# A change to a kernel

A Trainium2 kernel in raw Bass. Each change is traced through the code before it is run; then its result is given, and at the end why.

## The inputs

From the reference program:

~~~python
D_MODEL = 1024
BATCH = 1
SEQ = 512
DEPTH = 1
N_META = 16
BLOCK_Q = 128
A_HEADS = 8
A_HEAD_DIM = 64
A_WIDTH = A_HEADS * A_HEAD_DIM
IDX_HEADS = 8
IDX_DIM = 64
TOPK_MAX = 256
B_HEADS = 8
B_NOPE = 64
B_ROPE = 32
B_V = 64
B_WIDTH = B_HEADS * B_V
Q_LORA = 256
KV_LORA = 128
ROPE_THETA = 10000.0
REL_BUCKETS = 32
REL_MAX_DIST = 128
D_MIX = A_WIDTH + B_WIDTH
IN_SPLITS = (
    A_WIDTH,
    A_WIDTH,
    A_WIDTH,
    A_WIDTH,
    IDX_HEADS * IDX_DIM,
    IDX_DIM,
    IDX_HEADS,
    Q_LORA,
    KV_LORA,
    B_ROPE,
    B_WIDTH,
)
D_IN = sum(IN_SPLITS)
IN_OFFSETS = tuple(int(v) for v in np.cumsum(IN_SPLITS)[:-1])
ALPHA = (2.0 * DEPTH) ** 0.25
BETA = (8.0 * DEPTH) ** -0.25
LN_EPS = 1e-5
RMS_EPS = 1e-6
NEG = float(np.finfo(np.float32).min)
kernel_name = "hymba_dsa_mla_deepnorm"
_drawn_inputs = setup_inputs
def setup_inputs(seed: int = 0) -> dict:
    key = jax.random.key(seed)
    ks = jax.random.split(key, 16)
    f32 = jnp.float32
    nrm = lambda k, shape: jax.random.normal(k, shape, dtype=f32)
    return {
        "x": nrm(ks[0], (BATCH, SEQ, D_MODEL)),
        "meta_tokens": nrm(ks[1], (N_META, D_MODEL)),
        "ln_emb_g": 1.0 + 0.02 * nrm(ks[2], (D_MODEL,)),
        "ln_emb_b": 0.02 * nrm(ks[3], (D_MODEL,)),
        "w_in": nrm(ks[4], (DEPTH, D_MODEL, D_IN)) * D_MODEL ** -0.5,
        "w_uq": nrm(ks[5], (DEPTH, Q_LORA, B_HEADS * (B_NOPE + B_ROPE))) * Q_LORA ** -0.5,
        "q_norm_g": 1.0 + 0.02 * nrm(ks[6], (DEPTH, Q_LORA)),
        "w_ukv": nrm(ks[7], (DEPTH, KV_LORA, B_HEADS * (B_NOPE + B_V))) * KV_LORA ** -0.5,
        "kv_norm_g": 1.0 + 0.02 * nrm(ks[8], (DEPTH, KV_LORA)),
        "rel_bias": 0.2 * nrm(ks[9], (REL_BUCKETS, A_HEADS)),
        "w_out": nrm(ks[10], (DEPTH, D_MIX, D_MODEL)) * (D_MIX ** -0.5) * BETA,
        "ln_post_g": 1.0 + 0.02 * nrm(ks[11], (DEPTH, D_MODEL)),
        "ln_post_b": 0.02 * nrm(ks[12], (DEPTH, D_MODEL)),
    }
def setup_inputs(seed=0):
    import zlib
    import numpy as np
    out = dict(_drawn_inputs(seed))
    spreads = {}
    factors = {'ln_emb_g': 2.732,
     'ln_emb_b': 2.824,
     'q_norm_g': 8.0,
     'kv_norm_g': 8.0,
     'rel_bias': 8.0,
     'ln_post_g': 2.829,
     'ln_post_b': 2.887}
    for name, (base, spread) in spreads.items():
        noise = np.random.default_rng([zlib.crc32(name.encode()), seed]).standard_normal(out[name].shape)
        drawn = base * np.exp(spread * noise) if base else spread * noise
        out[name] = __import__('jax').numpy.asarray(drawn.astype(out[name].dtype))
    for name, factor in factors.items():
        out[name] = (out[name] * factor).astype(out[name].dtype)
    return out
~~~

## The kernel

This version passes the check below. Parts that the changes do not touch are left out, as marked.

~~~python
import math
from contextlib import ExitStack
import concourse.bass as bass
import concourse.mybir as mybir
import numpy as np
F32 = mybir.dt.float32
F32R = mybir.dt.float32r
BF16 = mybir.dt.bfloat16
ALU = mybir.AluOpType
ACT = mybir.ActivationFunctionType
AX_X = mybir.AxisListType.X
P = 128
D = 1024
DC = D // P
META = 16
NQ = 512
T = META + NQ
# ... lines 18 to 24 stand in the diff
ROPE = 32
QL = 256
KVL = 128
# ... lines 28 to 30 left out
BUCKETS = 32
# ... lines 32 to 34 left out
SCALE_A = HD ** -0.5
SCALE_B = (HD + ROPE) ** -0.5
# ... lines 37 to 40 left out
QA, KA, VA, GA, QI, KI, WI, CQ, CKV, KPE, GB = 0, 512, 1024, 1536, 2048, 2560, 2624, 2632, 2888, 3016, 3048
CHUNKS = [(128 * j, min(128, T - 128 * j)) for j in range(5)]
NK = [META + 128 * (i + 1) for i in range(QT)]
POFF = [0, 144, 416, 816]
PW = 1344
SOFF = [800, 0, 1024, 272]
UNITS = [[3, 1, 0], [2]]
CO = [0, 512, 912, 1184, 1328]
IOFF = [896, 1024, 512, 0]
IW = 1280
# ... lines 51 to 63 stand in the diff
SLOT, PREV = [], []
_pos, _owner = 0, {}
for _b in BLOCKS:
    if _b in WIDE and _pos % 2:
        _pos += 1
    if _b in EXTRA:
        SLOT.append(RING + EXTRA.index(_b))
        PREV.append(None)
        continue
    SLOT.append(_pos % RING)
# ... lines 74 to 83 stand in the diff
    order, loaded = [], [0]
    def need(block, extra=0):
        while loaded[0] < len(BLOCKS) and (loaded[0] <= NB[block] or extra):
            prev = PREV[loaded[0]]
            if (prev is not None and ("J",) + last_reader(prev) not in order
                    or BLOCKS[loaded[0]] in EXTRA and ("S", 2 * HEADS - 1) not in order):
                assert loaded[0] > NB[block], (block, BLOCKS[prev])
                break
            extra -= loaded[0] > NB[block]
# ... lines 93 to 122 stand in the diff
            job("qi", h // 2 + 2)
    for c in range(3, DC):
# ... lines 125 to 138 left out
    va = [(g, t) for g in range(2) for t in range(5)]
# ... lines 140 to 207 left out
    order.append(("LNC", QT - 1))
    return order
# ... lines 210 to 223 stand in the diff
LAST_JOB = [NJ[last_reader(_b)] for _b in range(len(BLOCKS))]
LAST_IN_JOB = max(n for n, j in enumerate(JOBS) if j[0] != "out")
TOPK_OPS = 2 * QT
def build(nc, x, meta, ln_emb_g, ln_emb_b, rel_bias, ln_post_g, ln_post_b, weights, gains, onehot, cos_t,
          sin_t, out):
    vec_dram = nc.dram_tensor("bias_vector", (HEADS, VECW), F32, kind="Internal").ap()
    bias_dram = nc.dram_tensor("bias_by_distance", (HEADS, P, VECW), F32, kind="Internal").ap()
    ctx = ExitStack()
    with ctx:
        def sb(name, shape, dt=F32, into=None):
            return (into or ctx).enter_context(nc.sbuf_tensor(name, shape, dt))
        def sem(name):
            return ctx.enter_context(nc.semaphore(name))
        res = sb("res", [P, QT, D])
        hh = sb("hh", [P, DC, T], F32R)
        hl = sb("hl", [P, DC, T], F32R)
        raw = sb("raw", [P, RAW, DC, P])
        wh = sb("wh", [P, DC, RING * P], F32R)
        wl = sb("wl", [P, DC, RING * P], F32R)
        pr = sb("pr", [P, 2, PW])
        pt = sb("pt", [P, 2, PW])
        mix = sb("mix", [P, DC, NQ])
# ... lines 246 to 249 left out
        ident = sb("ident", [P, P])
        identb = sb("identb", [P, P], BF16)
        causal = sb("causal", [P, 144], BF16)
        tmp = sb("tmp", [P, 2, NQ])
        wi = sb("wi", [P, QT, HEADS])
        top8 = sb("top8", [P, QT, 8])
        st = sb("st", [P, 5, 2, 6])
# ... lines 257 to 264 stand in the diff
        rden = sb("rden", [P, 2, 4])
        gain = sb("gain", [P, 2 * DC + 3])
        gcol, bcol = gain[:, 0:DC], gain[:, DC:2 * DC]
        qg, kvg = gain[:, 2 * DC:2 * DC + 2], gain[:, 2 * DC + 2:2 * DC + 3]
        rb = sb("rb", [BUCKETS, HEADS])
        wit = sb("wit", [HEADS, NQ])
        eps_ln = sb("eps_ln", [P, 1])
        eps_rms = sb("eps_rms", [P, 1])
        with ExitStack() as latent:
            k_b = sb("k_b", [96, 2, T], into=latent)
            q_b = sb("q_b", [96, 2, NQ], into=latent)
            cqh = sb("cqh", [P, 2, NQ], F32R, latent)
            cql = sb("cql", [P, 2, NQ], F32R, latent)
            ckh = sb("ckh", [P, T], F32R, latent)
            ckl = sb("ckl", [P, T], F32R, latent)
            qpe = sb("qpe", [P, 2, NQ], into=latent)
            cos_sb = sb("cos_sb", [P, T], into=latent)
            sin_sb = sb("sin_sb", [P, T], into=latent)
# ... lines 283 to 286 left out
        bias = sb("bias", [P, HEADS, T], into=sparse)
        ks = sb("ks", [P, 2, 2, T], F32R, sparse)
        pad = sb("pad", [P, 1152], into=sparse)
        with ExitStack() as index:
# ... lines 291 to 297 stand in the diff
        oh_sb = iw[0:BUCKETS, 0:VECW]
        vec_sb = mix[0:HEADS, 0:2, :].rearrange("p a n -> p (a n)")[:, 0:VECW]
        ps_s = ctx.enter_context(nc.psum_tensor("ps_s", [P, 1536], F32))
        ps_t = ctx.enter_context(nc.psum_tensor("ps_t", [P, 1024], F32))
        ps_o = ctx.enter_context(nc.psum_tensor("ps_o", [P, 512], F32))
        ps_j = ctx.enter_context(nc.psum_tensor("ps_j", [P, 2, 512], F32))
# ... lines 304 to 308 left out
        raw_in = [sem(f"raw_in{s}") for s in range(RAW)]
        vec_out = sem("vec_out")
# ... lines 311 to 314 left out
        y_out = sem("y_out")
        made = sem("made")
# ... lines 317 to 322 stand in the diff
        stats = sem("stats")
        root = sem("root")
        xn_done = sem("xn_done")
        x_t = sem("x_t")
        h_aff = sem("h_aff")
        h_high = sem("h_high")
        h_high_act = sem("h_high_act")
# ... lines 330 to 332 left out
        h_low = sem("h_low")
        meta_s = sem("meta_s")
        vec_mm = sem("vec_mm")
        vec_cp = sem("vec_cp")
        job_mm = sem("job_mm")
# ... lines 338 to 345 stand in the diff
        wi_cp = sem("wi_cp")
        i_mm = sem("i_mm")
# ... lines 348 to 363 left out
        ln_s = sem("ln_s")
        y_done = sem("y_done")
# ... lines 366 to 379 stand in the diff
        def ring_of(high, b):
            buf, slot = (wh if high else wl), SLOT[b]
            if slot >= RING:
                buf, slot = (wxh if high else wxl), slot - RING
            return cells(buf[:, :, slot * P:slot * P + P], b)
        def low_made(eng, b):
            eng.wait_ge(w_low, LOW_BY_DVE[:b + 1].count(False))
            if any(LOW_BY_DVE[:b + 1]):
                eng.wait_ge(w_low_dve, LOW_BY_DVE[:b + 1].count(True))
        def slot_free(eng, b):
            if PREV[b] is not None:
# ... lines 391 to 398 stand in the diff
        def high_part(act, b):
            act.wait_ge(raw_in[b % RAW], 16 * (b // RAW + 1))
            slot_free(act, b)
            act.activation(ring_of(True, b), raw_of(b), ACT.Copy).then_inc(w_high, 1)
# ... lines 403 to 409 left out
        def k_free(act, n):
            if n:
                act.wait_ge(s_mm, 2 * (HEADS + 2 * n))
            else:
# ... lines 414 to 420 stand in the diff
        def _(sp):
            sp.dma_start(x_meta, meta).then_inc(x_in[4], 16)
# ... lines 423 to 427 left out
            for b in range(len(BLOCKS)):
                if b >= RAW:
                    low_made(sp, b - RAW)
                sp.dma_start(raw_of(b), cells(weights[b], b)).then_inc(raw_in[b % RAW], 16)
# ... lines 432 to 440 stand in the diff
                    sp.dma_start(emb_b, ln_emb_b.partition_broadcast(P)).then_inc(emb_in, 16)
            sp.wait_ge(t_mm, 6 * HEADS)
# ... lines 443 to 450 left out
        def _(pool):
            pool.memset(ident[:, :], 0.0).then_inc(made, 1)
# ... lines 453 to 459 stand in the diff
            pool.affine_select(out=identb[:, :], in_=identb[:, :], compare_op=ALU.not_equal, fill=1.0, base=0,
                               pattern=[[-1, P]], channel_multiplier=1).then_inc(made, 1)
# ... lines 462 to 497 left out
        def _(act):
# ... lines 499 to 501 left out
            for n in range(6):
# ... lines 503 to 506 left out
                if n:
                    t, r = TILES[n - 1]
                    src = x_meta if t == 4 else res[:, t, :]
                    act.wait_ge(shift, 2 * n)
# ... lines 511 to 536 stand in the diff
                    j = NJ[kind, n, m]
                    bank = ps_j[:, j % 2, :]
# ... lines 539 to 553 stand in the diff
                            act.activation(qs[0:HD, n % 2, e, :], bank[HD * e:HD * e + HD, :], ACT.Copy,
                                           scale=SCALE_A).then_inc(job_act, 1)
# ... lines 556 to 561 stand in the diff
                        act.activation(v_b[0:r, m, :], bank[0:r, :], ACT.Copy).then_inc(job_act, 1)
                    elif kind == "qn":
# ... lines 564 to 588 left out
                elif stage == "BIAS":
                    act.wait_ge(rep_out, 16)
# ... lines 591 to 615 stand in the diff
                elif stage == "I":
                    h = arg[0]
                    if h == 2:
                        act.dma_start(bias_dram.rearrange("h p k -> p h k"),
                                      bass.AP(vec_dram.tensor, 0, [[0, P], [VECW, HEADS], [1, VECW]])).then_inc(rep_out, 16)
                    for u in range(3):
# ... lines 622 to 629 stand in the diff
                elif stage == "X":
# ... lines 631 to 676 left out
        def _(dve):
# ... lines 678 to 704 left out
            dve.tensor_tensor(mt, mt, bcol[:, :].unsqueeze(2).broadcast_to((P, DC, META)), ALU.add).then_inc(meta_s, 1)
            dve.wait_ge(meta_s, 2)
# ... lines 707 to 724 stand in the diff
                    j = NJ[kind, n, m]
# ... lines 726 to 743 stand in the diff
                                              ki[HD * v:HD * v + HD, v, s].bitcast(F32),
                                              ALU.subtract).then_inc(job_dve, 1)
# ... lines 746 to 777 left out
                    elif kind == "out":
# ... lines 779 to 781 left out
                        if n < 4:
                            dve.scalar_tensor_tensor(out=y, in0=y, scalar=ALPHA, in1=bank[:, 0:256], op0=ALU.mult,
                                                     op1=ALU.add).then_inc(job_dve, 1)
# ... lines 785 to 820 stand in the diff
                        dve.wait_ge(wi_cp, 1)
                        dve.wait_ge(made, 10)
# ... lines 823 to 913 left out
                elif stage == "LNB":
                    t = arg[0]
                    dve.wait_ge(job_dve, BY_DVE[NJ["out", 7, t] + 1])
# ... lines 917 to 923 stand in the diff
                                             in1=rstd[:, t:t + 1], op0=ALU.mult, op1=ALU.mult).then_inc(shift, 1)
# ... lines 925 to 933 left out
        def _(pe):
            pe.wait_ge(made, 2)
            pe.wait_ge(xn_done, 1)
            for c in range(DC):
                last = pe.transpose(ps_t[:, c * META:(c + 1) * META], x_meta[:, c * P:(c + 1) * P],
                                    ident[0:META, 0:META])
            last.then_inc(x_t, 1)
# ... lines 941 to 952 stand in the diff
            pe.wait_ge(made, 10)
            pe.wait_ge(meta_s, 4)
            def passes(dst, weights, states, rows, flip=False, ready=None, part=(True, True)):
                (wa, wb), (ha, hb) = weights, states
                n, count = 0, 3 * len(rows)
                for r in rows:
                    if ready:
                        ready(r)
                    for w, h in ((wa, ha), (wa, hb), (wb, ha)):
                        a, b = (h(r), w(r)) if flip else (w(r), h(r))
                        last = pe.matmul(dst, a, b, start=n == 0 and part[0], stop=n == count - 1 and part[1])
                        n += 1
                return last
            def both(high, low_, f):
                return (lambda r: f(high, r)), (lambda r: f(low_, r))
            def output_part(n, m, start, end):
# ... lines 969 to 976 left out
                return passes(dst, both(high, low_, lambda x, i: x[:, 2 * i:2 * i + 2, s:s + P]),
                              both(hh, hl, lambda x, i: x[:, base + i, m * P:m * P + P]), range(start, end),
                              flip=True, ready=ready if n in (0, 4, 5) and m == 0 else None, part=(start == 0, end == 4))
            for stage, *arg in ORDER:
# ... lines 981 to 987 stand in the diff
                    output_part(n, 0, 0, 3)
                elif stage == "J":
                    kind, n, m = arg
                    j = NJ[kind, n, m]
# ... lines 992 to 1019 stand in the diff
                        if kind == "qpe" and n == 0 and m == 0:
                            pe.wait_ge(low_act, 2)
# ... lines 1022 to 1028 left out
                    elif kind == "uv":
                        t0, r = CHUNKS[m]
                        if m == 0:
                            pe.wait_ge(low_act, 3)
                            pe.wait_ge(low_dve, 3)
                        last = passes(bank[0:r, :].rearrange("p (a n) -> p a n", a=4),
# ... lines 1035 to 1054 stand in the diff
                    last.then_inc(wi_mm, 1)
# ... lines 1056 to 1066 stand in the diff
                        pe.wait_ge(job_dve, BY_DVE[n])
                    for u, tiles in enumerate([[3], [2, 0], [1]]):
# ... lines 1069 to 1077 left out
                elif stage == "S":
# ... lines 1079 to 1081 left out
                    if g < HEADS and e == 0:
                        n = NJ["kn", p, 1] + 1
                        pe.wait_ge(job_act, BY_ACT[n])
# ... lines 1085 to 1091 stand in the diff
                        pe.wait_ge(job_dve, BY_DVE[n])
                        if p == 0:
                            pe.wait_ge(masked, QT + 1)
                    for u, tiles in enumerate(UNITS):
# ... lines 1096 to 1118 left out
                        last.then_inc(s_mm, 1)
                elif stage == "TP":
# ... lines 1121 to 1130 stand in the diff
                    last.then_inc(t_mm, 1)
                    if g:
# ... lines 1133 to 1168 left out
def weight_blocks(w_in, w_uq, w_ukv, w_out):
    got = np.zeros((len(BLOCKS), P, DC, P), np.float32)
    win = w_in[0].reshape(DC, P, -1).transpose(1, 0, 2)
    wout = w_out[0].reshape(DC, P, -1).transpose(1, 0, 2)
    wuq = w_uq[0].reshape(2, P, HEADS, HD + ROPE).transpose(1, 0, 2, 3)
# ... lines 1174 to 1183 stand in the diff
                got[b, :, 2 * g:2 * g + 2] = pe.reshape(P, 2, P)
                got[b, :, 4 + 2 * g:6 + 2 * g] = pe[..., swap].reshape(P, 2, P)
        elif kind in ("uv", "uqk"):
            if kind == "uv":
                got[b, :, 0:4] = wukv[:, :, HD:].reshape(P, 4, P)
            for p, (block, row) in enumerate(UP):
# ... lines 1190 to 1197 stand in the diff
        else:
            first = {"cq": CQ + n * P, "ckv": CKV, "qi": QI + n * P, "va": VA + n * P, "qa": QA + n * P,
# ... lines 1200 to 1203 left out
    half = BUCKETS // 2
# ... lines 1205 to 1232 left out
~~~

## The check

Each version is built for the chip and then run in the instruction-level simulator with its race detector on. The run must end, and the outputs must be finite and agree with the reference within bounds. A version can fail by a data race, a semaphore race, a deadlock, NaN or inf, wrong values, a read of memory that it has not written, or a refusal by the build. The simulator fills memory that was never written with NaN and refuses most reads of bytes that still belong to an earlier tile. The race detector takes semaphore waits and drains, with what follows from them, as order. Queue order serves between TensorE's matmuls and transposes, except in the row-tile case below; on another engine it does not order a compute instruction's write after an earlier compute instruction's read, whatever the distance. It also counts as data races, when nothing orders them, two engines on one PSUM bank and 32-partition quadrant, reads included; two matmuls from different row tiles of one tiling mode into one bank and quadrant; and two Pool instructions in which different Q7 cores both read or both write the same 16 partitions, the cores being counted from each operand's start partition. A wait on an engine's compute instruction covers its earlier compute instructions. Most reads of SBUF or PSUM bytes last written under another tensor's name are refused, padding included.

## Change 1, to the kernel above

~~~diff
--- before.py
+++ after.py
@@ -18,7 +18,6 @@
 QT = NQ // P
 TILES = [(4, META), (0, P), (1, P), (2, P), (3, P)]
 CUT = (512, 512, 512, 320)
-HIGH_BY_DVE = (2, 4, 6)
 HEADS = 8
 HD = 64
 PAIRS = HEADS // 2
@@ -51,13 +50,13 @@
 VECW = 656
 RING = 4
 RAW = 3
-BLOCKS = ([("cq", 0), ("cq", 1), ("ckv", 0), ("kpe", 0), ("ki", 0)] + [("qi", p) for p in range(PAIRS)]
+BLOCKS = ([("cq", 0), ("cq", 1), ("ckv", 0), ("kk", 0)] + [("qi", p) for p in range(PAIRS)]
           + [("gate", c) for c in range(DC)] + [("uqpe", 0), ("uv", 0), ("uqk", 1)])
 BLOCKS += [("va", 0), ("va", 1), ("va", 2), ("va", 3), ("uqk", 3)]
 for _p in range(PAIRS):
     BLOCKS += [("qa", _p), ("ka", _p)]
 BLOCKS += [("out", g) for g in range(8)]
-WIDE = {("cq", 0), ("ckv", 0), ("va", 0), ("va", 2)}
+WIDE = {("va", 0), ("va", 2)}
 EXTRA = [("out", 4), ("out", 5)]
 NB = {b: n for n, b in enumerate(BLOCKS)}
 UP = [(("uv", 0), 4), (("uqk", 1), 0), (("uqk", 1), 3), (("uqk", 3), 0)]
@@ -74,10 +73,11 @@
     PREV.append(_owner.get(_pos % RING))
     _owner[_pos % RING] = len(SLOT) - 1
     _pos += 1
-LOW_BY_DVE = [b in (("out", 0), ("out", 2), ("out", 4)) for b in BLOCKS]
+LOW_BY_DVE = [b in (("cq", 1), ("out", 0), ("out", 2), ("out", 4)) for b in BLOCKS]
+HIGH_BY_DVE = [b in (("cq", 0), ("cq", 1)) for b in BLOCKS]
 def last_reader(b):
     kind, n = BLOCKS[b]
-    return {"cq": ("cq", 0, 4), "ckv": ("ckv", 0, 4), "kpe": ("ckv", 0, 4), "ki": ("ki", 0, 1),
+    return {"ckv": ("ckv", 0, 1), "kk": ("kk", 0, 1),
             "uqpe": ("qpe", 1, 1), "uv": ("kn", 0, 1), "uqk": ("kn", 2 if n == 1 else 3, 1), "va": ("va", n // 2, 4),
             "ka": ("ka", n, 1), "out": ("out", n, 3)}.get(kind, (kind, n, 0))
 def schedule():
@@ -93,30 +93,32 @@
             order.append(("W", loaded[0]))
             loaded[0] += 1
     def job(kind, n=0, m=0, extra=1):
-        block = {"cq": ("cq", 1), "ckv": ("kpe", 0), "ki": ("ki", 0), "qpe": ("uqpe", 0), "uv": ("uv", 0),
+        block = {"cq": ("cq", 1), "ckv": ("ckv", 0), "kk": ("kk", 0), "qpe": ("uqpe", 0), "uv": ("uv", 0),
                  "qn": UP[n % PAIRS][0], "kn": UP[n % PAIRS][0], "va": ("va", 2 * n + 1)}.get(kind, (kind, n))
         need(block)
         order.append(("J", kind, n, m))
         need(block, extra)
-    for t in range(5):
-        job("cq", 0, t)
-    for t in range(5):
-        job("ckv", 0, t)
-        if t in (1, 4):
-            order.append(("RES", t // 4))
-    order.append(("RMS",))
-    job("ki", 0, 0)
-    job("ki", 0, 1)
+    job("cq", 0)
+    job("cq", 1)
+    order.append(("VEC",))
+    for m in range(2):
+        job("ckv", 0, m)
+    for m in range(2):
+        job("kk", 0, m)
+    order.append(("SS", 0))
     job("qi", 0)
+    order.append(("SS", 1))
+    order.append(("RES", 0))
+    job("qi", 1)
+    order.append(("RES", 1))
+    job("gate", 0)
     order.append(("RES", 2))
-    job("qi", 1)
-    order.append(("RES", 3))
-    order.append(("LOW", 0))
-    job("gate", 0)
-    order.append(("LOW", 1))
+    order.append(("WI",))
     rounds = list(range(ROUNDS))
     for h in range(HEADS):
         order.append(("I", h))
+        if h == 1:
+            order.append(("RES", 3))
         if h in (2, 4):
             job("gate", h // 2)
         if h in (1, 3):
@@ -210,14 +212,14 @@
 ORDER = schedule()
 JOBS = [s[1:] for s in ORDER if s[0] == "J"]
 NJ = {j: n for n, j in enumerate(JOBS)}
-EMPTY = {"cq": (1, 0), "ckv": (1, 0), "ki": (2, 2), "qi": (2, 2), "gate": (1, 0), "qpe": (0, 1), "uv": (1, 0),
+EMPTY = {"cq": (1, 1), "ckv": (1, 1), "kk": (4, 2), "qi": (2, 2), "gate": (1, 0), "qpe": (0, 1), "uv": (1, 0),
          "qn": (1, 1), "kn": (1, 1), "va": (1, 0), "qa": (2, 2), "ka": (4, 4), "out": (0, 1)}
 BY_ACT, BY_DVE = [0], [0]
 for _j in JOBS:
     BY_ACT.append(BY_ACT[-1] + EMPTY[_j[0]][0])
     BY_DVE.append(BY_DVE[-1] + EMPTY[_j[0]][1])
-BLOCK_OF = {"cq": lambda n, m: [("cq", 0), ("cq", 1)], "ckv": lambda n, m: [("ckv", 0), ("kpe", 0)],
-            "ki": lambda n, m: [("ki", 0)], "qpe": lambda n, m: [("uqpe", 0)], "uv": lambda n, m: [("uv", 0)],
+BLOCK_OF = {"cq": lambda n, m: [("cq", 0), ("cq", 1)], "ckv": lambda n, m: [("ckv", 0)],
+            "kk": lambda n, m: [("kk", 0)], "qpe": lambda n, m: [("uqpe", 0)], "uv": lambda n, m: [("uv", 0)],
             "qn": lambda n, m: [UP[n][0]], "kn": lambda n, m: [UP[n][0]],
             "va": lambda n, m: [("va", 2 * n), ("va", 2 * n + 1)]}
 MIXED = [s[1] for s in ORDER if s[0] == "MIX"]
@@ -257,8 +259,7 @@
         mv = sb("mv", [P, 5, 2])
         rstd = sb("rstd", [P, 5])
         nmr = sb("nmr", [P, 5])
-        sq = sb("sq", [P, 2, 5])
-        rq = sb("rq", [P, 2, 5])
+        ones = sb("ones", [P, P])
         mx = sb("mx", [P, 2, 4])
         nm = sb("nm", [P, 2, 4])
         den = sb("den", [P, 2, 4])
@@ -291,7 +292,10 @@
             ki = sb("ki", [P, 2, T], F32R, index)
             ci = sb("ci", [P, NQ], into=index)
         v_a = sb("v_a", [P, 5, HEADS * HD])
-        low = pr[:, :, :].rearrange("p b n -> p (b n)")[:, 0:5 * 456].rearrange("p (t n) -> p t n", t=5)
+        latent_t = mix[:, 2:DC, :].rearrange("p a n -> p (a n)")
+        cq_t, ckv_t = latent_t[:, 0:2 * NQ].rearrange("p (c n) -> p c n", c=2), latent_t[:, 2 * NQ:2 * NQ + T]
+        rq, rkv = latent_t[:, 2 * NQ + T:3 * NQ + T], latent_t[:, 3 * NQ + T:3 * NQ + 2 * T]
+        cq_sq, ckv_sq = pr[:, 0, 0:2 * NQ].rearrange("p (c n) -> p c n", c=2), pr[:, 1, 0:T]
         x_meta = pt[0:META, 1, 0:D]
         emb_g, emb_b = pt[:, 0, 0:D], pt[:, 1, 0:D]
         post_g, post_b = pr[:, 0, 0:D], pr[:, 1, 0:D]
@@ -317,6 +321,7 @@
         w_low = sem("w_low")
         w_low_dve = sem("w_low_dve")
         w_high = sem("w_high")
+        w_high_dve = sem("w_high_dve")
         scaled = sem("scaled")
         res_done = sem("res_done")
         zeroed = sem("zeroed")
@@ -338,8 +343,9 @@
         job_act = sem("job_act")
         job_dve = sem("job_dve")
         rope_t = sem("rope_t")
-        ssq = sem("ssq")
-        low_t = sem("low_t")
+        ss_mm = sem("ss_mm")
+        rms_r = sem("rms_r")
+        normed = sem("normed")
         low_act = sem("low_act")
         low_dve = sem("low_dve")
         wi_mm = sem("wi_mm")
@@ -366,14 +372,15 @@
         bn_s = sem("bn_s")
         eps = sem("eps")
         kp = sem("kp")
+        kp_swap = sem("kp_swap")
         def hbank(c):
-            return (ps_s[:, 512:1024], ps_o[:, :], ps_t[:, 512:1024], ps_j[:, 1, :])[c % 4]
-        def lbank(k):
-            return (ps_s if k % 2 == 0 else ps_t)[:, 0:T]
+            return (ps_s[:, 512:1024], ps_o[:, :], ps_t[:, 512:1024], ps_s[:, 1024:1536])[c % 4]
+        def vec_bank(n):
+            return (ps_s[0:HEADS, 0:512], ps_t[0:HEADS, P:P + VECW - 512])[n]
         def cells(buf, b):
             kind = BLOCKS[b][0]
             rows = {"uv": 7, "uqk": 6 if BLOCKS[b][1] == 1 else 3}.get(kind, DC)
-            cols = {"kpe": 72, "ki": HD}.get(kind, P)
+            cols = {"kk": HD + ROPE + HEADS}.get(kind, P)
             return buf[:, 0:rows, 0:cols]
         def raw_of(b):
             return cells(raw[:, b % RAW, :, :], b)
@@ -391,8 +398,13 @@
                 eng.wait_ge(job_mm, LAST_JOB[PREV[b]] + 1)
             if SLOT[b] >= RING:
                 eng.wait_ge(s_neg, 4 * HEADS)
+        def high_made(eng, b):
+            if HIGH_BY_DVE[b]:
+                eng.wait_ge(w_high_dve, HIGH_BY_DVE[:b + 1].count(True))
+            else:
+                eng.wait_ge(w_high, HIGH_BY_DVE[:b + 1].count(False))
         def low_part(eng, b, done):
-            eng.wait_ge(w_high, b + 1)
+            high_made(eng, b)
             slot_free(eng, b)
             eng.tensor_tensor(ring_of(False, b), raw_of(b), ring_of(True, b).bitcast(F32),
                               ALU.subtract).then_inc(done, 1)
@@ -414,7 +426,8 @@
                 act.wait_ge(s_mm, 2 * HEADS)
                 act.wait_ge(job_mm, NJ["kn", PAIRS - 1, 1] + 1)
                 act.wait_ge(rope_t, 2)
-                act.wait_ge(low_dve, 5)
+                act.wait_ge(low_dve, 3)
+                act.wait_ge(kp, 4)
                 act.wait_ge(qpe_in, 32 * PAIRS)
         block = ctx.enter_context(nc.Block())
         @block.sync
@@ -432,9 +445,6 @@
                 if b == 3:
                     sp.dma_start(cos_sb[:, :], cos_t).then_inc(tab_in, 16)
                     sp.dma_start(sin_sb[:, :], sin_t).then_inc(tab_in, 16)
-                if b == 5:
-                    sp.wait_ge(vec_cp, 2)
-                    sp.dma_start(vec_dram, vec_sb).then_inc(vec_out, 16)
                 if b == 4:
                     sp.wait_ge(x_t, DC + 1)
                     sp.dma_start(emb_g, ln_emb_g.partition_broadcast(P)).then_inc(emb_in, 16)
@@ -453,7 +463,7 @@
             pool.wait_ge(made, 1)
             pool.affine_select(out=ident[:, :], in_=ident[:, :], compare_op=ALU.not_equal, fill=1.0, base=0,
                                pattern=[[-1, P]], channel_multiplier=1).then_inc(made, 1)
-            for buf, value in ((identb[:, :], 0.0), (causal[:, :], 0.0), (ci[:, :], 0.0), (sq[:, :, :], 1.0),
+            for buf, value in ((identb[:, :], 0.0), (causal[:, :], 0.0), (ci[:, :], 0.0), (ones[:, :], 1.0),
                                (mask[:, :], 0.0)):
                 pool.memset(buf, value).then_inc(made, 1)
             pool.wait_ge(made, 7)
@@ -511,26 +521,15 @@
                     act.activation(src[0:r, :], src[0:r, :], ACT.Identity, bias=nmr[0:r, t:t + 1],
                                    scale=rstd[0:r, t:t + 1]).then_inc(xn_done, 1)
             act.wait_ge(par_in, 32)
-            high_part(act, 0)
             for c in range(DC):
                 act.wait_ge(x_t, c + 2)
-                if c >= 2:
-                    act.wait_ge(h_low, c - 1)
-                act.activation(tmp[:, c % 2, :], hbank(c), ACT.Identity, bias=bcol[:, c:c + 1],
-                               scale=gcol[:, c:c + 1]).then_inc(h_aff, 1)
-                if c not in HIGH_BY_DVE:
-                    act.wait_ge(h_aff, c + 1)
-                    act.activation(hh[:, c, META:T], tmp[:, c % 2, :], ACT.Copy).then_inc(h_high_act, 1)
-                if c == 2:
-                    high_part(act, 1)
-            for n in range(2):
-                act.wait_ge(vec_mm, n + 1)
-                w = (512, VECW - 512)[n]
-                act.activation(vec_sb[:, 512 * n:512 * n + w], ps_s[0:HEADS, 1024 * n:1024 * n + w],
-                               ACT.Copy).then_inc(vec_cp, 1)
+                act.activation(hh[:, c, META:T], hbank(c), ACT.Identity, bias=bcol[:, c:c + 1],
+                               scale=gcol[:, c:c + 1]).then_inc(h_high, 1)
+                if c == 4:
+                    high_part(act, 2)
             for stage, *arg in ORDER:
                 if stage == "W":
-                    if arg[0] >= 2:
+                    if arg[0] >= 3:
                         high_part(act, arg[0])
                 elif stage == "J":
                     kind, n, m = arg
@@ -539,15 +538,23 @@
                     if EMPTY[kind][0]:
                         act.wait_ge(job_mm, j + 1)
                     if kind == "cq":
-                        r = CHUNKS[m][1]
-                        act.activation(low[0:r, m, 0:QL], bank[0:r, 0:QL], ACT.Copy).then_inc(job_act, 1)
+                        act.activation(cq_t[:, n, :], bank, ACT.Copy).then_inc(job_act, 1)
                     elif kind == "ckv":
-                        r = CHUNKS[m][1]
-                        act.activation(low[0:r, m, QL:QL + 200], bank[0:r, 0:200], ACT.Copy).then_inc(job_act, 1)
-                    elif kind == "ki":
+                        act.activation(ckv_t[:, 264 * m:264 * m + 264], bank[:, 0:264], ACT.Copy).then_inc(job_act, 1)
+                    elif kind == "kk":
                         for v in range(2):
                             act.activation(ki[HD * v:HD * v + HD, v, 264 * m:264 * m + 264], bank[0:HD, 0:264],
                                            ACT.Copy).then_inc(job_act, 1)
+                        act.activation(k_b[HD:HD + ROPE, 1, 264 * m:264 * m + 264], bank[HD:HD + ROPE, 0:264],
+                                       ACT.Copy).then_inc(job_act, 1)
+                        a, b = (META, 0) if m == 0 else (0, 264 - META)
+                        act.activation(wit[:, b:b + 264 - a], bank[HD + ROPE:HD + ROPE + HEADS, a:264],
+                                       ACT.Copy).then_inc(job_act, 1)
+                        if m:
+                            half = ROPE // 2
+                            act.wait_ge(job_act, BY_ACT[j + 1])
+                            act.dma_start(k_b[HD:HD + half, 0, :], k_b[HD + half:HD + ROPE, 1, :]).then_inc(kp_swap, 16)
+                            act.dma_start(k_b[HD + half:HD + ROPE, 0, :], k_b[HD:HD + half, 1, :]).then_inc(kp_swap, 16)
                     elif kind in ("qi", "qa"):
                         q_free(act, kind, n)
                         for e in range(2):
@@ -556,6 +563,8 @@
                     elif kind == "gate":
                         if n == 0:
                             act.wait_ge(vec_out, 16)
+                        if n == 2:
+                            act.wait_ge(low_dve, 3)
                         act.activation(mix[:, n, :], bank, ACT.Silu).then_inc(job_act, 1)
                     elif kind == "uv":
                         r = CHUNKS[m][1]
@@ -591,25 +600,31 @@
                     act.wait_ge(s_mm, 2 * HEADS)
                     act.wait_ge(job_mm, NJ["kn", PAIRS - 1, 1] + 1)
                     act.wait_ge(rope_t, 2)
-                    act.wait_ge(low_dve, 5)
+                    act.wait_ge(low_dve, 3)
+                    act.wait_ge(kp, 4)
                     act.wait_ge(qpe_in, 32 * PAIRS)
                     spread_bias(0)
-                elif stage == "RMS":
-                    act.wait_ge(ssq, 10)
-                    for k, n in enumerate((QL, KVL)):
-                        act.activation(rq[:, k, :], sq[:, k, :], ACT.Sqrt, bias=eps_rms[:, 0:1],
-                                       scale=1.0 / n).then_inc(root, 1)
-                elif stage == "LOW":
-                    for c in range(2) if arg[0] == 0 else ():
-                        act.wait_ge(low_t, c + 1)
-                        act.activation(cqh[:, c, :], lbank(c)[:, META:T], ACT.Copy,
-                                       scale=qg[:, c:c + 1]).then_inc(low_act, 1)
-                    if arg[0] == 0:
-                        continue
-                    act.wait_ge(low_t, 3)
-                    act.activation(ckh[:, :], lbank(2), ACT.Copy, scale=kvg[:, 0:1]).then_inc(low_act, 1)
-                    act.wait_ge(low_t, 4)
-                    act.activation(wit[:, :], lbank(3)[64:72, META:T], ACT.Copy).then_inc(low_act, 1)
+                elif stage == "VEC":
+                    act.wait_ge(vec_mm, 2)
+                    for n in range(2):
+                        w = (512, VECW - 512)[n]
+                        act.activation(vec_sb[:, 512 * n:512 * n + w], vec_bank(n), ACT.Copy).then_inc(vec_cp, 1)
+                    act.wait_ge(vec_cp, 2)
+                    act.dma_start(vec_dram, vec_sb).then_inc(vec_out, 16)
+                elif stage == "SS" and arg[0] == 0:
+                    act.wait_ge(ss_mm, 1)
+                    act.activation(rq, ps_s[:, 0:NQ], ACT.Sqrt, bias=eps_rms[:, 0:1], scale=1.0 / QL).then_inc(root, 1)
+                    for c in range(2):
+                        act.wait_ge(normed, c + 1)
+                        act.activation(cqh[:, c, :], cq_t[:, c, :], ACT.Copy).then_inc(low_act, 1)
+                elif stage == "SS":
+                    act.wait_ge(ss_mm, 2)
+                    for m in range(2):
+                        act.activation(rkv[:, 264 * m:264 * m + 264], ps_s[:, 512 + 512 * m:776 + 512 * m], ACT.Sqrt,
+                                       bias=eps_rms[:, 0:1], scale=1.0 / KVL).then_inc(root, 1)
+                    act.wait_ge(normed, 3)
+                    act.activation(ckh[:, :], ckv_t, ACT.Copy).then_inc(low_act, 1)
+                elif stage == "WI":
                     act.wait_ge(wi_mm, 1)
                     act.activation(wi[:, :, :], ps_o[:, 0:QT * HEADS].rearrange("p (t h) -> p t h", t=QT),
                                    ACT.Copy, scale=SCALE_W).then_inc(wi_cp, 1)
@@ -622,8 +637,6 @@
                         act.wait_ge(i_mm, 3 * h + u + 1)
                         if h >= 2:
                             act.wait_ge(i_add, 4 * (h - 1))
-                        elif h == 0 and u == 0:
-                            act.wait_ge(low_t, 4)
                         w = (512, 512, 256)[u]
                         act.activation(pr[:, h % 2, 512 * u:512 * u + w], ps_s[:, 512 * u:512 * u + w],
                                        ACT.Relu).then_inc(i_relu, 1)
@@ -707,18 +720,23 @@
             dve.tensor_copy(hh[:, :, 0:META], mt).then_inc(meta_s, 1)
             dve.wait_ge(meta_s, 3)
             dve.tensor_tensor(hl[:, :, 0:META], mt, hh[:, :, 0:META].bitcast(F32), ALU.subtract).then_inc(meta_s, 1)
+            for n in range(2):
+                dve.wait_ge(raw_in[n], 16)
+                dve.tensor_copy(ring_of(True, n), raw_of(n)).then_inc(w_high_dve, 1)
+            low_part(dve, 1, w_low_dve)
             for c in range(DC):
-                if c in HIGH_BY_DVE:
-                    dve.wait_ge(h_aff, c + 1)
-                    dve.tensor_copy(hh[:, c, META:T], tmp[:, c % 2, :]).then_inc(h_high, 1)
-                    dve.wait_ge(h_high, len([d for d in HIGH_BY_DVE if d <= c]))
-                else:
-                    dve.wait_ge(h_high_act, c + 1 - len([d for d in HIGH_BY_DVE if d <= c]))
+                dve.wait_ge(x_t, c + 2)
+                if c >= 2:
+                    dve.wait_ge(h_low, c - 1)
+                dve.tensor_scalar(tmp[:, c % 2, :], hbank(c), gcol[:, c:c + 1], bcol[:, c:c + 1], ALU.mult,
+                                  ALU.add).then_inc(h_aff, 1)
+                dve.wait_ge(h_aff, c + 1)
+                dve.wait_ge(h_high, c + 1)
                 dve.tensor_tensor(hl[:, c, META:T], tmp[:, c % 2, :], hh[:, c, META:T].bitcast(F32),
                                   ALU.subtract).then_inc(h_low, 1)
             for stage, *arg in ORDER:
                 if stage == "W":
-                    if LOW_BY_DVE[arg[0]]:
+                    if LOW_BY_DVE[arg[0]] and arg[0] > 1:
                         low_part(dve, arg[0], w_low_dve)
                 elif stage == "J":
                     kind, n, m = arg
@@ -726,18 +744,15 @@
                     bank = ps_j[:, j % 2, :]
                     if EMPTY[kind][1]:
                         dve.wait_ge(job_mm, j + 1)
-                    if kind in ("cq", "ckv"):
-                        r, k, w = CHUNKS[m][1], int(kind == "ckv"), (KVL if kind == "ckv" else QL)
-                        a = low[0:r, m, QL * k:QL * k + w]
+                    if kind == "cq":
                         dve.wait_ge(job_act, BY_ACT[j + 1])
-                        if kind == "cq" and m == 0:
-                            dve.wait_ge(made, 6)
-                        if k or m:
-                            dve.wait_ge(ssq, 5 * k + m)
-                        dve.tensor_tensor_reduce(tmp[0:r, 1, 0:w], a, a, 1.0, 0.0, ALU.mult, ALU.add,
-                                                 sq[0:r, k, m:m + 1]).then_inc(ssq, 1)
-                    elif kind == "ki":
+                        dve.tensor_tensor(cq_sq[:, n, :], bank, cq_t[:, n, :], ALU.mult).then_inc(job_dve, 1)
+                    elif kind == "ckv":
+                        s = slice(264 * m, 264 * m + 264)
                         dve.wait_ge(job_act, BY_ACT[j + 1])
+                        dve.tensor_tensor(ckv_sq[:, s], bank[:, 0:264], ckv_t[:, s], ALU.mult).then_inc(job_dve, 1)
+                    elif kind == "kk":
+                        dve.wait_ge(job_act, BY_ACT[j] + 2)
                         s = slice(264 * m, 264 * m + 264)
                         for v in range(2):
                             dve.tensor_tensor(ki[HD - HD * v:P - HD * v, v, s], bank[0:HD, 0:264],
@@ -785,36 +800,34 @@
                         else:
                             dve.wait_ge(job_dve, BY_DVE[NJ["out", n - 4, m] + 1])
                             dve.tensor_tensor(y, y, bank[:, 0:256], ALU.add).then_inc(job_dve, 1)
-                elif stage == "RMS":
-                    dve.wait_ge(root, 7)
-                    dve.reciprocal(rq[:, :, :], rq[:, :, :]).then_inc(ssq, 1)
-                    dve.wait_ge(ssq, 11)
-                    for t, (_, r) in enumerate(CHUNKS):
-                        for k, (a, b) in enumerate([(0, QL), (QL, QL + KVL)]):
-                            dve.tensor_scalar(low[0:r, t, a:b], low[0:r, t, a:b], rq[0:r, k, t:t + 1], None,
-                                              ALU.mult).then_inc(ssq, 1)
-                elif stage == "LOW":
-                    for c in range(2) if arg[0] == 0 else ():
+                elif stage == "SS" and arg[0] == 0:
+                    dve.wait_ge(root, 6)
+                    dve.reciprocal(rq, rq).then_inc(rms_r, 1)
+                    dve.wait_ge(rms_r, 1)
+                    for c in range(2):
+                        dve.scalar_tensor_tensor(out=cq_t[:, c, :], in0=cq_t[:, c, :], scalar=qg[:, c:c + 1], in1=rq,
+                                                 op0=ALU.mult, op1=ALU.mult).then_inc(normed, 1)
+                    for c in range(2):
                         dve.wait_ge(low_act, c + 1)
-                        dve.scalar_tensor_tensor(out=cql[:, c, :], in0=lbank(c)[:, META:T], scalar=qg[:, c:c + 1],
-                                                 in1=cqh[:, c, :].bitcast(F32), op0=ALU.mult,
-                                                 op1=ALU.subtract).then_inc(low_dve, 1)
-                    if arg[0] == 0:
-                        continue
+                        dve.tensor_tensor(cql[:, c, :], cq_t[:, c, :], cqh[:, c, :].bitcast(F32),
+                                          ALU.subtract).then_inc(low_dve, 1)
+                elif stage == "SS":
+                    dve.wait_ge(root, 8)
+                    dve.reciprocal(rkv, rkv).then_inc(rms_r, 1)
+                    dve.wait_ge(rms_r, 2)
+                    dve.scalar_tensor_tensor(out=ckv_t, in0=ckv_t, scalar=kvg[:, 0:1], in1=rkv, op0=ALU.mult,
+                                             op1=ALU.mult).then_inc(normed, 1)
                     dve.wait_ge(low_act, 3)
-                    dve.scalar_tensor_tensor(out=ckl[:, :], in0=lbank(2), scalar=kvg[:, 0:1],
-                                             in1=ckh[:, :].bitcast(F32), op0=ALU.mult,
-                                             op1=ALU.subtract).then_inc(low_dve, 1)
-                    dve.wait_ge(low_act, 4)
+                    dve.tensor_tensor(ckl[:, :], ckv_t, ckh[:, :].bitcast(F32), ALU.subtract).then_inc(low_dve, 1)
+                    k0, k1 = k_b[HD:HD + ROPE, 0, :], k_b[HD:HD + ROPE, 1, :]
+                    dve.wait_ge(kp_swap, 32)
                     dve.wait_ge(tab_in, 32)
-                    dve.tensor_tensor(k_b[64:96, 0, :], lbank(3)[0:32, :], cos_sb[0:32, :], ALU.mult).then_inc(kp, 1)
-                    dve.tensor_tensor(k_b[64:96, 1, :], lbank(3)[32:64, :], sin_sb[32:64, :],
-                                      ALU.mult).then_inc(low_dve, 1)
-                    dve.wait_ge(kp, 1)
-                    dve.wait_ge(low_dve, 4)
-                    dve.tensor_tensor(k_b[64:96, 0, :], k_b[64:96, 0, :], k_b[64:96, 1, :], ALU.add).then_inc(kp, 1)
+                    dve.tensor_tensor(k1, k1, cos_sb[HD:HD + ROPE, :], ALU.mult).then_inc(kp, 1)
+                    dve.tensor_tensor(k0, k0, sin_sb[HD:HD + ROPE, :], ALU.mult).then_inc(kp, 1)
                     dve.wait_ge(kp, 2)
-                    dve.tensor_copy(k_b[64:96, 1, :], k_b[64:96, 0, :]).then_inc(low_dve, 1)
+                    dve.tensor_tensor(k0, k0, k1, ALU.add).then_inc(kp, 1)
+                    dve.wait_ge(kp, 3)
+                    dve.tensor_copy(k1, k0).then_inc(kp, 1)
                 elif stage == "I":
                     h = arg[0]
                     if h == 0:
@@ -917,7 +930,7 @@
                     dve.bn_stats(st[:, t, 1, :], res[:, t, 512:1024]).then_inc(bn_s, 1)
                     dve.wait_ge(bn_s, 10 + 2 * t + 2)
                     dve.bn_aggr(mv[:, t, :], st[:, t, :, :].rearrange("p a b -> p (a b)")).then_inc(stats, 1)
-                    dve.wait_ge(root, 7 + t + 1)
+                    dve.wait_ge(root, 8 + t + 1)
                     dve.reciprocal(rstd[:, t:t + 1], rstd[:, t:t + 1]).then_inc(shift, 1)
                     dve.wait_ge(shift, 10 + 2 * t + 1)
                     dve.scalar_tensor_tensor(out=nmr[:, t:t + 1], in0=mv[:, t, 0:1], scalar=-1.0,
@@ -941,12 +954,12 @@
             pe.wait_ge(oh_in, 16)
             pe.wait_ge(par_in, 32)
             for n, (a, b) in enumerate([(0, 512), (512, VECW)]):
-                pe.matmul(ps_s[0:HEADS, 1024 * n:1024 * n + b - a], rb[:, :], oh_sb[:, a:b], start=True,
-                          stop=True).then_inc(vec_mm, 1)
+                pe.matmul(vec_bank(n), rb[:, :], oh_sb[:, a:b], start=True, stop=True).then_inc(vec_mm, 1)
             pe.wait_ge(xn_done, 5)
             for c in range(DC):
                 if c >= 4:
                     pe.wait_ge(h_aff, c - 3)
+                    pe.wait_ge(h_high, c - 3)
                 for t in range(QT):
                     last = pe.transpose(hbank(c)[:, t * P:(t + 1) * P], res[:, t, c * P:(c + 1) * P], ident[:, :])
                 last.then_inc(x_t, 1)
@@ -981,7 +994,7 @@
                 if stage == "EARLY":
                     n = 4 + arg[0]
                     j = NJ["out", n, 0]
-                    pe.wait_ge(w_high, NB["out", n] + 1)
+                    high_made(pe, NB["out", n])
                     low_made(pe, NB["out", n])
                     pe.wait_ge(job_act, BY_ACT[j - 1])
                     pe.wait_ge(job_dve, BY_DVE[j - 1])
@@ -992,28 +1005,40 @@
                     bank = ps_j[:, j % 2, :]
                     b = max(NB[x] for x in BLOCK_OF.get(kind, lambda n, m, k=kind: [(k, n)])(n, m))
                     first = min(NB[x] for x in BLOCK_OF.get(kind, lambda n, m, k=kind: [(k, n)])(n, m))
-                    pe.wait_ge(w_high, b + 1)
+                    if kind == "cq":
+                        if n == 0:
+                            high_made(pe, b)
+                            low_made(pe, b)
+                            for c in range(DC):
+                                pe.wait_ge(h_low, c + 1)
+                                for k in range(2):
+                                    last = passes(ps_j[:, k, :], both(wh, wl, lambda x, c: x[:, c, k * P:k * P + P]),
+                                                  both(hh, hl, lambda x, c: x[:, c, META:T]), [c],
+                                                  part=(c == 0, c == DC - 1))
+                                    if c == DC - 1:
+                                        last.then_inc(job_mm, 1)
+                        continue
+                    high_made(pe, b)
                     low_made(pe, b)
                     if j >= 2:
                         pe.wait_ge(job_act, BY_ACT[j - 1])
                         if BY_DVE[j - 1]:
                             pe.wait_ge(job_dve, BY_DVE[j - 1])
                     s = SLOT[first] * P
-                    if kind in ("cq", "ckv", "va", "out"):
-                        w = {"cq": QL, "ckv": 200, "va": 256, "out": 256}[kind]
+                    if kind in ("va", "out"):
+                        w = 256
                         if kind == "out":
                             early = n in (4, 5) and m == 0
                             last = output_part(n, m, 3 if early else 0, 4)
                         else:
                             t0, r = CHUNKS[m]
                             last = passes(bank[0:r, 0:w], both(wh, wl, lambda x, c: x[:, c, s:s + w]),
-                                          both(hh, hl, lambda x, c: x[:, c, t0:t0 + r]), range(DC), flip=True,
-                                          ready=(lambda c: pe.wait_ge(h_low, c + 1)) if j == 0 else None)
+                                          both(hh, hl, lambda x, c: x[:, c, t0:t0 + r]), range(DC), flip=True)
                     elif kind in ("qi", "qa", "gate"):
                         last = passes(bank, both(wh, wl, lambda x, c: x[:, c, s:s + P]),
                                       both(hh, hl, lambda x, c: x[:, c, META:T]), range(DC))
-                    elif kind in ("ki", "ka"):
-                        r = HD if kind == "ki" else P
+                    elif kind in ("ckv", "kk", "ka"):
+                        r = HD + ROPE + HEADS if kind == "kk" else P
                         last = passes(bank[0:r, 0:264], both(wh, wl, lambda x, c: x[:, c, s:s + r]),
                                       both(hh, hl, lambda x, c: x[:, c, 264 * m:264 * m + 264]), range(DC))
                     elif kind in ("qpe", "qn"):
@@ -1035,20 +1060,21 @@
                                       both(wh, wl, lambda x, c: x[:, 0:4, s:s + P]),
                                       both(ckh, ckl, lambda x, c: x[:, t0:t0 + r]), range(1), flip=True)
                     last.then_inc(job_mm, 1)
-                elif stage == "LOW":
-                    pe.wait_ge(ssq, 21)
-                    pe.wait_ge(vec_cp, 2)
-                    for k in (2 * arg[0], 2 * arg[0] + 1):
-                        a, b = [(0, P), (P, QL), (QL, QL + KVL), (QL + KVL, 456)][k]
-                        if k >= 2:
-                            pe.wait_ge(low_act, k - 1)
-                            pe.wait_ge(low_dve, k - 1)
-                        for t, (t0, r) in enumerate(CHUNKS):
-                            last = pe.transpose(lbank(k)[0:b - a, t0:t0 + r], low[0:r, t, a:b], ident[0:r, 0:r])
-                        last.then_inc(low_t, 1)
+                elif stage == "SS":
+                    pe.wait_ge(made, 6)
                     if arg[0] == 0:
-                        continue
-                    pe.wait_ge(low_act, 4)
+                        pe.wait_ge(vec_cp, 2)
+                        pe.wait_ge(job_dve, BY_DVE[NJ["cq", 1, 0] + 1])
+                        for c in range(2):
+                            last = pe.matmul(ps_s[:, 0:NQ], ones[:, :], cq_sq[:, c, :], start=c == 0, stop=c == 1)
+                    else:
+                        pe.wait_ge(job_dve, BY_DVE[NJ["ckv", 0, 1] + 1])
+                        for m in range(2):
+                            last = pe.matmul(ps_s[:, 512 + 512 * m:776 + 512 * m], ones[:, :],
+                                             ckv_sq[:, 264 * m:264 * m + 264], start=True, stop=True)
+                    last.then_inc(ss_mm, 1)
+                elif stage == "WI":
+                    pe.wait_ge(job_act, BY_ACT[NJ["kk", 0, 1] + 1])
                     for t in range(QT):
                         last = pe.transpose(ps_o[:, HEADS * t:HEADS * t + HEADS], wit[:, t * P:(t + 1) * P],
                                             ident[0:HEADS, 0:HEADS])
@@ -1056,11 +1082,10 @@
                 elif stage == "I":
                     h = arg[0]
                     if h == 0:
-                        n = NJ["ki", 0, 1] + 1
+                        n = NJ["kk", 0, 1] + 1
                         pe.wait_ge(job_act, BY_ACT[n])
                         pe.wait_ge(job_dve, BY_DVE[n])
-                        pe.wait_ge(low_act, 3)
-                        pe.wait_ge(low_dve, 3)
+                        pe.wait_ge(root, 8)
                     if h % 2 == 0:
                         n = NJ["qi", h // 2, 0] + 1
                         pe.wait_ge(job_act, BY_ACT[n])
@@ -1085,7 +1110,7 @@
                         pe.wait_ge(job_dve, BY_DVE[n])
                         pe.wait_ge(qpe_in, 32 * (p + 1))
                         if p == 0:
-                            pe.wait_ge(low_dve, 5)
+                            pe.wait_ge(kp, 4)
                     if g >= HEADS and e == 0:
                         n = max(NJ["ka", p, 1], NJ["qa", p, 0]) + 1
                         pe.wait_ge(job_act, BY_ACT[n])
@@ -1121,10 +1146,7 @@
                     g = arg[0]
                     src = pr[:, g % 2, :]
                     pe.wait_ge(scaled, 4 * g + 4)
-                    if g == 0:
-                        pe.wait_ge(low_act, 4)
-                        pe.wait_ge(low_dve, 4)
-                    else:
+                    if g:
                         pe.wait_ge(t_act, 2 * g)
                     for i in range(QT):
                         last = pe.transpose(ps_t[:, i * P:(i + 1) * P], src[:, POFF[i]:POFF[i] + P], ident[:, :])
@@ -1174,10 +1196,10 @@
     wukv = w_ukv[0].reshape(P, HEADS, 2 * HD)
     swap = [*range(ROPE // 2, ROPE), *range(ROPE // 2)]
     for b, (kind, n) in enumerate(BLOCKS):
-        if kind == "kpe":
-            got[b, :, :, 0:32] = win[:, :, KPE:KPE + 32]
-            got[b, :, :, 32:64] = win[:, :, [KPE + k for k in swap]]
-            got[b, :, :, 64:72] = win[:, :, WI:WI + HEADS]
+        if kind == "kk":
+            got[b, :, :, 0:HD] = win[:, :, KI:KI + HD]
+            got[b, :, :, HD:HD + ROPE] = win[:, :, KPE:KPE + ROPE]
+            got[b, :, :, HD + ROPE:HD + ROPE + HEADS] = win[:, :, WI:WI + HEADS]
         elif kind == "uqpe":
             for g in range(2):
                 pe = wuq[:, :, 4 * g:4 * g + 4, HD:]
@@ -1190,8 +1212,6 @@
                 if block == (kind, n):
                     got[b, :, row:row + 2] = wuq[:, :, 2 * p:2 * p + 2, 0:HD].reshape(P, 2, P)
                     got[b, :, row + 2] = wukv[:, 2 * p:2 * p + 2, 0:HD].reshape(P, P)
-        elif kind == "ki":
-            got[b, :, :, 0:HD] = win[:, :, KI:KI + HD]
         elif kind == "out":
             c, col = (4 if n < 4 else 0), 256 * (n % 4)
             got[b] = wout[:, c:c + 4, col:col + 256].reshape(P, DC, P)
~~~

### Trace

1. Hunks in order.
- Constants: `HIGH_BY_DVE` the tuple goes. `kpe` and `ki` merge into block `kk`. `WIDE` shrinks. `LOW_BY_DVE` and a new per-block `HIGH_BY_DVE` are set. `last_reader` changes.
- `schedule`: two whole `cq` jobs, then VEC, two `ckv`, two `kk`, SS 0, SS 1, WI, with the RES entries moved.
- `EMPTY`: cq (1,1), ckv (1,1), kk (4,2).
- Buffers: `sq` goes and `ones` comes. `latent_t` lies in `mix[:, 2:8]`, and the squares lie in `pr`.
- Semaphores: `w_high_dve`, `ss_mm`, `rms_r`, `normed` and `kp_swap` are new; `ssq` and `low_t` go.
- PSUM: `hbank(3)` moves to `ps_s[:, 1024:1536]`. `vec_bank` is `ps_s` bank 0 and `ps_t` columns 128:272.
- ACT: h high parts straight from `hbank`, the `kk` copies with two DMAs, and VEC, SS and WI. The SP store of `vec_sb` moves to ACT.
- DVE: high parts of blocks 0 and 1, `tmp` from `hbank`, squares, SS, and the k rotation.
- PE: vec matmuls, the `cq` pair, SS matmuls, WI, and altered waits.
- `weight_blocks`: column packing of `kk`.

2. Ring slots. cq0, cq1, ckv, kk take positions 0 to 3; qi0 to qi3 take 4 to 7; gates take 8 to 15; uqpe, uv, uqk1 take 16, 17, 18. Position 19 is odd and va0 is wide, so va0 takes 20, slot 0. The previous owner of slot 0 is cq0 for qi0, with last reader ("cq",0,0), so `job_mm` >= 1. For qi1 it is 2. The k=0 increment follows the last read of slot 0, and the k=1 increment the last read of slot 1. These are sound. The `need` assertion for W10 (owner qi2) is met at gate 0: 10 > 8, so it breaks harmlessly. The va blocks now wait on uqpe, uv, uqk1 and gate7. The order of those jobs is in lines left out, so nothing is concluded there.

3. High and low parts. DVE makes highs 0 and 1 with `w_high_dve` 1 and 2. `low_part(dve, 1, ...)` asks for `HIGH_BY_DVE[:2].count(True)` = 2, which is met. Block 2 gives w_high 1, from ACT at c == 4, and the count of False up to 2 is 1. The loop skips W below 3 on ACT and below 2 on DVE, so no part is made twice.

4. The h loop. ACT runs `act.wait_ge(x_t, c + 2)` and then `act.activation(hh[:, c, META:T], hbank(c), ...)` with `h_high`. DVE runs `dve.wait_ge(x_t, c + 2)`, for c >= 2 also `h_low` >= c - 1, and then `dve.tensor_scalar(tmp[:, c % 2, :], hbank(c), ...)` with `h_aff`. Does anything order the two reads of one bank?
- c = 0: `hbank(0)` is `ps_s[:, 512:1024]`, all 128 partitions. ACT needs x_t 2 and DVE needs x_t 2. DVE's `wait_ge(h_high, c + 1)` comes after its bank read, before the subtraction. ACT has no wait on `h_aff` at all.
- c = 4: the same bank again. PE waited for h_aff 1 and h_high 1 before refilling. DVE waits h_low 3, which implies h_high 3, not 5. ACT waits x_t 6 only.
- c = 7: `ps_s[:, 1024:1536]`, DVE h_low 6, ACT x_t 9; neither read is ordered against the other.
The removed version had ACT alone read the bank and DVE read only `tmp`. Now two engines read one bank and all four quadrants with nothing between them. The Trainium skill, on PSUM bank collisions, says that a ScalarE read with a VectorE read on one bank and quadrant collides, and the check counts reads. This is a conflict.

5. The vec matmuls. PE transposes the meta rows to `ps_t[:, 0:128]`, increments x_t to 1, waits oh_in and par_in, and writes `vec_bank(1)` = `ps_t[0:8, 128:272]`. That is the same 2 KiB bank, quadrant 0. Is the reader of the meta columns finished? PE has no wait on `meta_s` until `pe.wait_ge(meta_s, 4)`, after the h transposes. The reading instruction itself is in lines left out, but some engine other than PE has to take those columns after x_t 1. The bytes differ while the bank does not, so a second conflict is likely.

6. The `cq` matmuls. Banks `ps_j[:, 0]` and `ps_j[:, 1]` each have start at c = 0 and stop at c = 7. The interleaved groups sit in different banks, so neither clears the other's bits. `hbank` no longer uses `ps_j`. job_mm becomes 1, then 2. DVE squares after `BY_ACT[j + 1]`, so the ACT copy is ordered first.

7. `kk`. Four ACT increments per job match EMPTY. DVE starts at `BY_ACT[j] + 2` while ACT still reads bank rows 64:104. DVE reads rows 0:64, so quadrants 2 and 3 against 0 and 1 do not meet. `wit` takes columns 0:248 from m = 0 (264 - 16) and 248:512 from m = 1, which is exact. The swap DMAs wait for `BY_ACT[j + 1]`, and DVE waits kp_swap 32 for both. The rotation inputs all start at partition 64, one quadrant.

8. `mix` aliasing. cq_t takes 0:1024, ckv_t 1024:1552, rq 1552:2064 and rkv 2064:2592, inside 3072. Gate 2 writes `mix[:, 2]` after low_dve 3. DVE's last read of these bytes is the ckl subtraction, and ACT's own reads are ordered through low_act. `vec_sb` in chunks 0 and 1 is kept by vec_out 16.

9. SS. SS 0 waits vec_cp 2 before overwriting `ps_s` bank 0. Root counts run 5, then 6 for rq, then 7 and 8 for rkv, and `LNB` uses 8 + t + 1, so they agree. PE at I 0 waits root 8, so the Sqrt reads of `ps_s` are over. `pr` is next written by Relu after ACT waited ss_mm 2.

10. Weighing. The two unordered reads of step 4 lie wholly in printed lines and hold for every c. The bank sharing of step 5 could precede them but leans on a left-out reader. Both belong to the same class. No deadlock or count error was found that would come earlier. The forecast is a PSUM bank conflict, reported as a data race in the opening phase.

Verdict before the run: it fails with a data race (chance of passing: 4 in 100).

### Result

The version failed with a data race.

~~~text
PsumBankConflict: PSUM bank conflict (core 0): DVE READ(ps_t) and the earlier PE WRITE(ps_t) both use PSUM bank 3, partitions 0-31, and nothing orders them: the earlier instruction is PE instruction #10 and engine DVE is only synchronized with PE instructions through #8.
Prior Instruction I-2422 :  PE Matmult out=[dt.float32@ps_t_set+128:[[1024, 8], [1, 144]]] in=[dt.float32@iw_set+512:[[1280, 32], [1, 144]], dt.float32@rb_set:[[8, 32], [1, 8]]] start_tensor_calc=True stop_tensor_calc=True tile_size=(32, 32) tile_position=(0, 0)  update:S[vec_mm]++1
Current Instruction I-1264 : DVE TensorTensor wait:S[x_t]>=1 out=[dt.float32@iw_set+1024:[[1280, 128], [1, 128]]] in=[dt.float32@ps_t_set:[[1024, 128], [1, 128]], dt.float32@gain_set:[[19, 128], [1, 8], [0, 16]]] op=AluOpType.mult  update:S[meta_s]++1
~~~

## Trying a fix

Step 5 found it: PE #10 writes `ps_t` from column 128, DVE reads columns 0:128 of that bank 3, partitions 0-31, synchronized only through PE #8. PE needs `meta_s` >= 1, that read's increment. Step 4's unordered `hbank` reads need `h_high` before DVE's read.

~~~diff
--- before.py
+++ after.py
@@ -729,8 +729,8 @@
                 if c >= 2:
                     dve.wait_ge(h_low, c - 1)
+                dve.wait_ge(h_high, c + 1)
                 dve.tensor_scalar(tmp[:, c % 2, :], hbank(c), gcol[:, c:c + 1], bcol[:, c:c + 1], ALU.mult,
                                   ALU.add).then_inc(h_aff, 1)
                 dve.wait_ge(h_aff, c + 1)
-                dve.wait_ge(h_high, c + 1)
                 dve.tensor_tensor(hl[:, c, META:T], tmp[:, c % 2, :], hh[:, c, META:T].bitcast(F32),
                                   ALU.subtract).then_inc(h_low, 1)
@@ -954,4 +954,5 @@
             pe.wait_ge(oh_in, 16)
             pe.wait_ge(par_in, 32)
+            pe.wait_ge(meta_s, 1)
             for n, (a, b) in enumerate([(0, 512), (512, VECW)]):
                 pe.matmul(vec_bank(n), rb[:, :], oh_sb[:, a:b], start=True, stop=True).then_inc(vec_mm, 1)
~~~

The `meta_s` wait puts DVE's meta read before both vec matmuls, and that read needs only `x_t` from PE. Moving the `h_high` wait orders ACT's bank read before DVE's; ACT waits on nothing from DVE in that loop apart from data already made, so no cycle appears. No count changes. The remaining risk is a second fault in the rewritten latent stages or in left-out lines, which the early stop hid. A pass is likelier than not. Chance of passing: 73 in 100.

The patched version passed the check.

The run confirms that no conflict is left in the simulator; the patched version was not run on a chip. The patch cures the reported fault. The vec matmul for n = 0 also waits, though it writes `ps_s`, so its overlap with the meta read is given up, as is that of the two `hbank(c)` reads. The need of the `hbank` hunk, which was not tested alone, rests on step 4. The forecast's "ACT waits on nothing from DVE in that loop apart from data already made" holds for ACT's own waits; `pe.wait_ge(h_aff, c - 3)` reaches ACT through `x_t`, but it concerns earlier c only, so no cycle follows.

## Why change 1 failed

PSUM order is owed per bank and quadrant, not per byte: so say the message and the Trainium skill on PSUM bank collisions. The earlier kernel kept the second vec matmul in `ps_s`, another bank, and let ACT alone read `hbank(c)`. By that page a TensorE write overlapping a VectorE read raises an error and can return wrong data to the read, so the change can go wrong on a chip when the two overlap.

The trace in hindsight. The forecast of a PSUM bank conflict was right. Step 5 found the reported pair but called it only "likely", because the DVE reader stood in left-out lines; the message confirms it. Step 4's conflict stands in the printed lines, but no message shows it and no run tested it alone. The patched version does not have it, since DVE now waits `h_high` >= c + 1 before `tensor_scalar`; that makes PE's kept `h_high` wait redundant, as `h_aff` follows it. Step 10 weighed step 4's conflict as the surer one, and the run met step 5's first. Steps 4 and 5, the deciding ones, hold.

To carry over. When a change moves a PSUM output into free columns of a bank or lets a second engine read a bank, check that every other engine's access to that bank and quadrant is ordered against it, by semaphore waits or drains and what follows from them, and not just that the bytes differ.
